# A change to a kernel

A Trainium2 kernel in raw Bass. Each change is traced through the code before it is run; then its result is given, and at the end why.

## The inputs

From the reference program:

~~~python
D_MODEL = 1024
BATCH = 1
SEQ = 256
DEPTH = 2
HEAD_DIM = 64
ROPE_DIM = HEAD_DIM // 4
ROPE_THETA = 500000.0
NORM_EPS = 1e-6
Q_BLOCK = 128
SCALE = HEAD_DIM ** -0.5
NEG = -1e30
FORCE = 1e9
NSA_HEADS = 5
CMP_BLOCK = 32
CMP_STRIDE = 16
CMP_HIDDEN = 128
SLC_BLOCK = 64
SLC_TOPN = 16
WIN = 512
DSA_HEADS = 5
IDX_HEADS = 8
IDX_DIM = 32
IDX_ROPE_DIM = IDX_DIM // 4
DSA_TOPK_MAX = 256
DIL_PAIRS = ((128, 1), (512, 4), (2048, 16))
DIL_HEADS_PER_GROUP = 2
DIL_HEADS = len(DIL_PAIRS) * DIL_HEADS_PER_GROUP
DIL_KEYS = DIL_PAIRS[0][0] // DIL_PAIRS[0][1] + 1
D_MIX = (NSA_HEADS + DSA_HEADS + DIL_HEADS) * HEAD_DIM
D_FF = 2816
CONV_WIDTH = 3
IN_SPLITS = (
    NSA_HEADS * HEAD_DIM,
    HEAD_DIM, HEAD_DIM,
    HEAD_DIM, HEAD_DIM,
    HEAD_DIM, HEAD_DIM,
    3 * NSA_HEADS,
    DSA_HEADS * HEAD_DIM, HEAD_DIM, HEAD_DIM,
    IDX_HEADS * IDX_DIM, IDX_DIM, IDX_HEADS,
    DIL_HEADS * HEAD_DIM, DIL_HEADS * HEAD_DIM, DIL_HEADS * HEAD_DIM,
)
DEPTH_2 = 1
def setup_inputs(seed=0):
    out = dict(first_inputs(seed))
    for name, value in second_inputs(seed + 1).items():
        if name != "x":
            out[name + "_2"] = value
    return out
def setup_inputs(seed=0):
    import zlib
    import numpy as np
    out = dict(_drawn_inputs(seed))
    spreads = {}
    factors = {'cmp_pos': 4.847,
     'conv_b': 3.905,
     'lru_b_a_2': 64.0,
     'lru_b_x_2': 52.181,
     'hgrn_norm_2': 3.982,
     'lru_conv_b_2': 4.097}
    for name, (base, spread) in spreads.items():
        noise = np.random.default_rng([zlib.crc32(name.encode()), seed]).standard_normal(out[name].shape)
        drawn = base * np.exp(spread * noise) if base else spread * noise
        out[name] = jnp.asarray(drawn.astype(out[name].dtype))
    for name, factor in factors.items():
        out[name] = (out[name] * factor).astype(out[name].dtype)
    return out
~~~

## The kernel

This version passes the check below. Parts that the changes do not touch are left out, as marked.

~~~python
from contextlib import ExitStack
from itertools import zip_longest
import numpy as np
import concourse.bass as bass
from concourse import mybir
F32 = mybir.dt.float32
F32R = mybir.dt.float32r
BF16 = mybir.dt.bfloat16
ALU = mybir.AluOpType
ACT = mybir.ActivationFunctionType
AX = mybir.AxisListType
D = 1024
L = 256
# ... lines 14 to 30 left out
def second_layout():
    at, n = {}, 0
    for name, w in (("lp", 8), ("lcw", 8), ("lcb", 2), ("psc", 2),
# ... lines 34 to 105 left out
    def wait_ge(self, sem, value):
        if self.seen.get(sem.name, 0) < value:
            self.e.wait_ge(sem, value)
            self.seen[sem.name] = value
# ... lines 110 to 114 left out
def program(nc, wst, prm, msk, prm2, gains, lvl, xt, x, out):
    ctx = ExitStack()
    with ctx:
# ... lines 118 to 132 left out
        hb2 = sb("hb2", [128, 8, 2, L], F32R)
        hh, hl = hb2[:, :, 0, :], hb2[:, :, 1, :]
# ... lines 135 to 145 left out
        E = sb("E", [128, 4, 512])
# ... lines 147 to 154 left out
        PB = [ctx.enter_context(nc.psum_tensor(f"pb{i}", [128, 512], F32)) for i in range(8)]
# ... lines 156 to 183 left out
        norm_of = {n: nscr[i % 2] for i, n in enumerate(
            [("n1", 0), ("n2", 0), ("n1", 1), ("n2", 1), "final", ("mp", 2), "post1", ("lp", 2), "post2"])}
# ... lines 186 to 203 left out
        hidden = E[:, 3, 0:256]
# ... lines 205 to 212 left out
        ks, qs = (E[:, i, :].rearrange("p (f q) -> p f q", f=2) for i in range(2))
        dd = [E[:, 2 + i, :].rearrange("p (f q) -> p f q", f=2) for i in range(2)]
# ... lines 215 to 223 left out
        ua, uu = (E[:, i, :].rearrange("p (f q) -> p f q", f=2) for i in range(2))
# ... lines 225 to 246 left out
        def merged_at(b):
            if b >= 2:
                return hh[:, 2 * b:2 * b + 2, :], hl[:, 2 * b:2 * b + 2, :]
            return (mg[:, 0, :, :], mg[:, 1, :, :]) if b else (gh[:, 0, :, :], gl[:, 0, :, :])
        def mixed_at(b):
            if b < 2:
                return gh[:, b, :, :], gl[:, b, :, :]
            return hh[:, 2 * b:2 * b + 2, :], hl[:, 2 * b:2 * b + 2, :]
# ... lines 255 to 273 left out
        (hi, squares, diag, hh_done, proj0, qk_a, gate_exp, relu, tanh_h, exped, pt_a, last_v, ce_turned, mix_hh, act,
         ff_low, ff_cc, ff_tanh, gh_done, gated, normed_a, sums_hi, tokens_hi) = act_all = signals(
            SQ, "hi squares diag hh_done proj0 qk_a gate_exp relu tanh_h exped pt_a last_v ce_turned mix_hh act "
                "ff_low ff_cc ff_tanh gh_done gated normed_a sums_hi tokens_hi")
        (lo_v, x_new, mean_sq, hl_done, proj1, roped, qk_v, zeroed, pos_done, scored, cmp_v, maxed, normed, selected,
         mix_hl, pt_v, dve, ff_sum, ff_conv, ff_glu, gl_done, level_w, picked, b_used, divisor, sums_lo, tokens_sum, tokens_lo,
         total) = dve_all = signals(
            VQ, "lo_v x_new mean_sq hl_done proj1 roped qk_v zeroed pos_done scored cmp_v maxed normed selected "
                "mix_hl pt_v dve ff_sum ff_conv ff_glu gl_done level_w picked b_used divisor sums_lo tokens_sum "
# ... lines 283 to 319 left out
        ups = [tile_at[2, "up", j, 0] for j in range(16)]
# ... lines 321 to 323 left out
        def split_slot(m):
            if m in ups:
                return nth[ups[ups.index(m) % 2]] % SPL
            if m == downs[15]:
                return split_slot(ups[14])
# ... lines 329 to 331 left out
        def slot_before(m):
            if m in ups[2:]:
                return ups[ups.index(m) - 2]
            if m == downs[15]:
                return ups[14]
# ... lines 337 to 396 left out
        def weights_at(j):
            i = 2 * (j // 2 % 3) + j % 2
            return E[:, i, :] if i < 4 else XN[:, 0, 512 * (i - 4):512 * (i - 4) + 512]
# ... lines 400 to 405 left out
            on_act = k == NS and (j % 2 or len(hs) == 1 and t == 0) or k == DI and t == 1 and j % 2
            return normed_a if on_act else normed
        def third(i):
            return (2 * THIRD - 2 + i, 0, 0), (2 * THIRD - 2 + i, 1, 1), (2 * THIRD + i, 0, 2)
        def segments(j):
            k, t, hs = jobs[j]
            return [(q, h) for h in hs for q in ((SL, WI) if k == NS else (k,))]
        def columns(j):
            return [segment(q, h, jobs[j][1])[0] for q, h in segments(j)]
        OUTB = {(0, 0): 4, (1, 0): 5, (0, 1): 0, (1, 1): 1}
        DOWNB = {(t, n): 4 + 2 * t + n for t in range(2) for n in range(2)}
        LAST_DOWN = (10, 10, 15)
        TURNB = {"n1": ((2, 3), (4, 5)), "n2": ((2, 3), (6, 7)), "mp": ((2, 3), (0, 1)), "lp": ((2, 3), (4, 5))}
        def squared(n, t, h):
            if n[0] == "mp":
                return E[:, 2 + t, :] if h else XN[:, 1, 512 * t:512 * t + 512]
            if n[0] == "lp":
                return E[:, 2 + t, :] if h else rl[:, t, :]
            return XN[:, t, 512 * h:512 * h + 512]
        def stream_ready(n, t, h):
            name, l = n
            if name == "n2":
                return x_new[("out", l), t, h]
            if name == "lp":
                return x_new["post1", t, h]
            return x_new[("down", l - 1), t, h] if l else (s_x, 16)
        def last_down(l, t, n):
            m = tile_at[l, "down", LAST_DOWN[l], 0]
# ... lines 434 to 439 stand in the diff
            x1, x2 = view[:, :, :, 0:r2], view[:, :, :, r2:2 * r2]
            tb = [w[:, 0:n].rearrange("p (t h r) -> p t h r", t=2, r=r2) for w in room]
            def tab(name):
                return par(name).rearrange("p (t r) -> p t r", t=2).unsqueeze(2).broadcast_to([128, 2, nh, r2])
            e.tensor_tensor(tb[0], x1, tab(cos), ALU.mult)
            e.tensor_tensor(tb[1], x2, tab(sin), ALU.mult)
            e.tensor_tensor(tb[2], x2, tab(cos), ALU.mult)
            e.tensor_tensor(tb[3], x1, tab(sin), ALU.mult).then_inc(*step())
            q.wait_ge(*q.prev)
            e.tensor_tensor(x1, tb[0], tb[1], ALU.subtract)
            e.tensor_tensor(x2, tb[2], tb[3], ALU.add).then_inc(*done)
        def tensor_program(e):
            q = TQ
            free = [None] * 8
            def bank_free(b):
                if free[b] is not None:
                    q.wait_ge(*free[b])
            def weights_ready(m):
                q.wait_ge(*hi[m])
                for low in lows(m):
                    q.wait_ge(*low)
            def keep_warm(bank, *widths):
                q.wait_ge(*dve["warm"])
                bank_free(bank)
                for w in widths:
                    mm = e.matmul(PB[bank][:, 0:w], PT[:, 1, 0:128], PT[:, 1, 0:w], start=True, stop=True)
                mm.then_inc(*warm_mm())
            def cleared(*banks):
                q.wait_ge(*zero_g["sums"])
                for b in banks:
                    bank_free(b)
                    e.matmul(PB[b][:, :], PT[:, 1, 0:128], PT[:, 1, :], start=True, stop=False)
            def turn_half(n, h, *ts):
                for t in ts:
                    q.wait_ge(*stream_ready(n, t, h))
                    for i in range(4):
                        b = TURNB[n[0]][h][i // 2]
                        if t == 0 and i % 2 == 0:
                            bank_free(b)
# ... lines 479 to 481 left out
                        if t and i % 2:
                            mm.then_inc(*turned(n, 2 * h + i // 2))
                            free[b] = hl_done[n, k]
            def tokens_half(m, t, bank, k0, first, last, ready, high_first=None, between=None,
                            source=lambda k: (hh[:, k, :], hl[:, k, :]), ks=(0, 1, 2, 3)):
                wh, wl = (w.rearrange("p (k c) -> p k c", k=4) for w in parts(m))
                s, o = slice(t * 128, t * 128 + 128), PB[bank][:, :]
                weights_ready(m)
                if first:
                    bank_free(bank)
                for k in ks:
                    high, low = source(k0 + k)
                    if not high_first:
                        q.wait_ge(*ready[k0 + k])
# ... lines 496 to 498 left out
                    mm = e.matmul(o, high[:, s], wl[:, k, :], start=False, stop=False)
# ... lines 500 to 503 left out
                for k in range(4) if high_first else ():
                    q.wait_ge(*ready[k0 + k])
# ... lines 506 to 508 left out
            def very_first(m, banks, ready):
                wh, wl = (w.rearrange("p (k c) -> p k c", k=4) for w in parts(m))
                for pair in range(2):
                    for t in range(2):
                        s, o = slice(128 * t, 128 * t + 128), PB[banks[t]][:, :]
                        bank_free(banks[t])
                        for k in (2 * pair, 2 * pair + 1):
                            q.wait_ge(*(hi[m] if k == 3 else hi["quarter", k]))
                            q.wait_ge(*ready[k])
                            e.matmul(o, hh[:, k, s], wh[:, k, :], start=k == 0, stop=False)
                            e.matmul(o, hl[:, k, s], wh[:, k, :], start=False, stop=False)
                for t in range(2):
                    s, o = slice(128 * t, 128 * t + 128), PB[banks[t]][:, :]
                    for k in range(4):
                        q.wait_ge(*(lo_v[m] if k == 3 else lo_v["quarter", k]))
                        mm = e.matmul(o, hh[:, k, s], wl[:, k, :], start=False, stop=False)
                    mm.then_inc(*(used(m) if t else half_used(m)))
            def weights_high_first(m, banks, k0, pieces, ready):
                wh, wl = (w.rearrange("p (k c) -> p k c", k=4) for w in parts(m))
                for t in range(2):
                    s, o = slice(128 * t, 128 * t + 128), PB[banks[t]][:, :]
                    for k in range(4):
                        q.wait_ge(*pieces[k // 2])
                        q.wait_ge(*ready[k0 + k])
                        e.matmul(o, hh[:, k0 + k, s], wh[:, k, :], start=False, stop=False)
                        e.matmul(o, hl[:, k0 + k, s], wh[:, k, :], start=False, stop=False)
                q.wait_ge(*lo_of(m)[m])
                for t in range(2):
                    s, o = slice(128 * t, 128 * t + 128), PB[banks[t]][:, :]
                    for k in range(4):
                        mm = e.matmul(o, hh[:, k0 + k, s], wl[:, k, :], start=False, stop=k == 3)
                    mm.then_inc(*(used(m) if t else half_used(m)))
            def by_tokens(m, banks, k0, first, last, ready, **source):
                for t in range(2):
                    tokens_half(m, t, banks[t], k0, first, last, ready, **source)
            def features(m, bank, j, k0, k1, ready):
                wh, wl = (w.rearrange("p (k c) -> p k c", k=8) for w in parts(m))
                if k0 == 0 and j == 0:
                    weights_ready(m)
                    bank_free(bank)
                o = PB[bank][:, j * L:j * L + L]
                s = slice(j * 128, j * 128 + 128)
                for k in range(k0, k1):
                    q.wait_ge(*ready[k])
                    e.matmul(o, wh[:, k, s], hh[:, k, :], start=k == 0, stop=False)
                    e.matmul(o, wh[:, k, s], hl[:, k, :], start=False, stop=False)
                    mm = e.matmul(o, wl[:, k, s], hh[:, k, :], start=False, stop=k == 7)
                if k1 == 8:
                    mm.then_inc(*(used(m) if j else half_used(m)))
            def features_high_first(m, bank, ready, high):
                wh, wl = (w.rearrange("p (k c) -> p k c", k=8) for w in parts(m))
                weights_ready(m)
                bank_free(bank)
                o = PB[bank][:, 0:L]
                for k in range(8):
                    q.wait_ge(*high[k // 2])
                    e.matmul(o, wh[:, k, 0:128], hh[:, k, :], start=k == 0, stop=False)
                    e.matmul(o, wl[:, k, 0:128], hh[:, k, :], start=False, stop=False)
                for k in range(8):
                    q.wait_ge(*ready[k])
                    mm = e.matmul(o, wh[:, k, 0:128], hl[:, k, :], start=False, stop=k == 7)
                mm.then_inc(*half_used(m))
            def by_features(m, bank, ready):
                for j in range(2):
                    features(m, bank, j, 0, 8, ready)
            def wide_features(m, bank, j, k0, k1, ready):
                wh, wl = (w.rearrange("p (k c) -> p k c", k=8) for w in parts(m))
                if k0 == 0:
                    if j == 0:
                        weights_ready(m)
                    bank_free(bank)
                s = slice(j * 128, j * 128 + 128)
                both, high = PB[bank][:, :], PB[bank][:, 0:L]
                for k in range(k0, min(k1, 7)):
                    q.wait_ge(*ready[k])
                    e.matmul(both, wh[:, k, s], hb2[:, k, :, :].rearrange("p i q -> p (i q)"), start=k == 0, stop=False)
                    e.matmul(high, wl[:, k, s], hh[:, k, :], start=False, stop=False)
                if k1 == 8:
                    q.wait_ge(*ready[7])
                    e.matmul(high, wl[:, 7, s], hh[:, 7, :], start=False, stop=False)
                    mm = e.matmul(both, wh[:, 7, s], hb2[:, 7, :, :].rearrange("p i q -> p (i q)"), start=False, stop=True)
                    mm.then_inc(*(used(m) if j else half_used(m)))
            def wide_by_k(m, banks, ready, high):
                behind = 2
                wh, wl = (w.rearrange("p (k c) -> p k c", k=8) for w in parts(m))
                blocks = [(slice(j * 128, j * 128 + 128), PB[banks[j]]) for j in range(2)]
                weights_ready(m)
                for i in range(8 + behind):
                    if i < 8:
                        q.wait_ge(*high[i])
                        for s, b in blocks:
                            e.matmul(b[:, 0:L], wl[:, i, s], hh[:, i, :], start=False, stop=False)
                    k = i - behind
                    if k >= 0:
                        q.wait_ge(*ready[k])
                        for j, (s, b) in enumerate(blocks):
                            mm = e.matmul(b[:, :], wh[:, k, s], hb2[:, k, :, :].rearrange("p i q -> p (i q)"), start=False,
                                          stop=k == 7)
                            if k == 7:
                                mm.then_inc(*(used(m) if j else half_used(m)))
            def wide(m, banks, ready):
                wh, wl = (w.rearrange("p (k c) -> p k c", k=8) for w in parts(m))
                blocks = [(slice(j * 128, j * 128 + 128), PB[banks[j]]) for j in range(2)]
                q.wait_ge(*hi[m])
                for (s, b), bank in zip(blocks, banks):
                    bank_free(bank)
                    for k in range(7):
                        q.wait_ge(*ready[k])
                        e.matmul(b[:, :], wh[:, k, s], hb2[:, k, :, :].rearrange("p i q -> p (i q)"), start=k == 0, stop=False)
                q.wait_ge(*ready[7])
                q.wait_ge(*lo_of(m)[m])
                for s, b in blocks:
                    for k in range(8):
                        e.matmul(b[:, 0:L], wl[:, k, s], hh[:, k, :], start=False, stop=False)
# ... lines 623 to 641 stand in the diff
                wh, wl = (w.rearrange("p (k c) -> p k c", k=4) for w in parts(m))
                sh, sl = (w.rearrange("p (k c) -> p k c", k=3) for w in sums_parts(j))
                ah, al = (g[:, j % 2, :, :].rearrange("p f (t q) -> p t f q", t=2) for g in (gh, gl))
                th_, tl_ = (g[j % 2].rearrange("p (i q) -> p i q", i=4) for g in (tokens_high, tokens_low))
                pair = {1: (ah[:, 0, 0, :], al[:, 0, 0, :], wh[:, 0, :], wl[:, 0, :]),
                        2: (ah[:, 0, 1, :], al[:, 0, 1, :], wh[:, 1, :], wl[:, 1, :]),
                        4: (ah[:, 1, 1, :], al[:, 1, 1, :], wh[:, 2, :], wl[:, 2, :]),
                        3: (th_[:, 3, :], tl_[:, 3, :], wh[:, 3, :], wl[:, 3, :]),
                        5: (th_[:, 1, :], tl_[:, 1, :], sh[:, 0, :], sl[:, 0, :]),
                        6: (th_[:, 2, :], tl_[:, 2, :], sh[:, 1, :], sl[:, 1, :]),
                        7: (th_[:, 0, :], tl_[:, 0, :], sh[:, 2, :], sl[:, 2, :])}
                for n in names:
                    if n in (1, 2, 4):
                        weights_ready(m)
                        q.wait_ge(*gl_done[m])
                    else:
                        q.wait_ge(*tokens_lo[j])
                    if n in (5, 6):
                        q.wait_ge(*sums_lo[j])
                    if n == 7:
                        q.wait_ge(*sums_lo_g[j])
                    if j == 15 and n in (4, 3):
                        q.wait_ge(*right_lo_g[15])
                    b = PRODUCTB[n]
                    if j == 0:
                        bank_free(b)
                    o, (high, low, w_high, w_low) = PB[b][:, :], pair[n]
# ... lines 669 to 675 left out
            def down(m, j, last):
                wh, wl = (w.rearrange("p (k c) -> p k c", k=2) for w in parts(m))
                weights_ready(m)
                q.wait_ge(*gl_done[m])
                if j == 0:
                    for b in range(4, 8):
                        bank_free(b)
                for t in range(2):
                    s = slice(128 * t, 128 * t + 128)
                    for k in range(2):
                        ah, al = gh[:, j % 2, k, s], gl[:, j % 2, k, s]
                        for n in range(2):
# ... lines 688 to 690 left out
                            e.matmul(o, ah, wl[:, k, c], start=False, stop=False)
                            mm = e.matmul(o, al, wh[:, k, c], start=False, stop=last and k == 1)
                    mm.then_inc(*(used(m) if t else half_used(m)))
            def down_quarter(l, t, n):
                j = LAST_DOWN[l]
                m = tile_at[l, "down", j, 0]
                wh, wl = (w.rearrange("p (k c) -> p k c", k=2) for w in parts(m))
# ... lines 698 to 700 left out
                for k in range(2):
                    e.matmul(o, gh[:, j % 2, k, s], wh[:, k, c], start=False, stop=False)
                    e.matmul(o, gh[:, j % 2, k, s], wl[:, k, c], start=False, stop=False)
                    mm = e.matmul(o, gl[:, j % 2, k, s], wh[:, k, c], start=False, stop=k == 1)
                mm.then_inc(*(used(m) if t and n else half_used(m, t, n)))
                if l < 2:
                    free[DOWNB[t, n]] = x_new[("down", l), t, n]
            def spread_scales(n, bank):
                l = n[1]
                q.wait_ge(*ones_set[min(l, 1)])
                bank_free(bank)
# ... lines 712 to 715 left out
                free[bank] = dve[l, "spread"]
            def layer(l):
# ... lines 718 to 720 left out
                def project(b, k, banks):
                    by_tokens(tile_at[l, "in", b, k], banks, 4 * k, k == 0, k == 1, n1)
                    if k:
                        free[banks[0]], free[banks[1]] = proj(l, b, 0), proj(l, b, 1)
# ... lines 725 to 727 left out
                def transposed(first, last):
                    q.wait_ge(s_ident, 16)
                    for n in range(first, last + 1):
                        b = PAIRB[n]
                        bank_free(b)
# ... lines 733 to 736 left out
                        free[b] = qk(l, n)
                def indexer(t):
# ... lines 739 to 741 left out
                    for h in range(4):
                        bank_free(4 + h)
# ... lines 744 to 749 left out
                    for h in range(4):
                        free[4 + h] = relu[l, t, h]
                def compress():
                    q.wait_ge(*pos_done[l])
                    q.wait_ge(*zeroed["PT"])
                    bank_free(4)
# ... lines 756 to 770 left out
                else:
# ... lines 772 to 774 left out
                    free[0], free[1] = proj(l, 0, 0), proj(l, 0, 1)
# ... lines 776 to 804 left out
                for j in range(11):
# ... lines 806 to 809 left out
                    free[0], free[1], free[2], free[3] = (ff_sum[l, j, i] for i in range(4))
# ... lines 811 to 815 left out
            def attention(l, transposed, evicted):
                n1 = [hl_done[("n1", l), k] for k in range(8)]
                mix = [mix_hl[l, k // 2] for k in range(8)]
                def part(b, k, t, ks=(0, 1, 2, 3)):
                    tokens_half(tile_at[l, "in", b, k], t, 6 + t, 4 * k, k == 0, k == 1, n1, ks=ks)
                    if k and ks[-1] == 3:
                        free[6 + t] = proj(l, b, t)
# ... lines 823 to 848 left out
                def scores(p):
                    js = halves_of(p)
                    q.wait_ge(s_msk, 16)
                    for j in js:
# ... lines 853 to 859 left out
                        bank_free(j % 2)
# ... lines 861 to 872 left out
                    for j in js:
                        free[j % 2] = exped[l, j]
                def turned(p):
                    for j in halves_of(p):
                        b, n = 2 + j % 2, len(segments(j)) * (jobs[j][1] + 1) * 128
                        q.wait_ge(*norm_done(j)[l, j])
                        bank_free(b)
# ... lines 880 to 882 left out
                        free[b] = pt_done(j)[l, j]
# ... lines 884 to 897 left out
                def values(p, *banks):
# ... lines 899 to 901 left out
                    for b in banks:
                        bank_free(b)
# ... lines 904 to 917 left out
                def keys_and_values():
# ... lines 919 to 923 left out
                    free[4] = cmp_v[l, "vbd"]
                def compressed_scores():
# ... lines 926 to 928 left out
                    bank_free(5)
# ... lines 930 to 934 left out
                    free[5] = cmp_v[l, "scores"]
                def compressed_turned():
                    q.wait_ge(*cmp_v[l, "softmax"])
                    bank_free(5)
# ... lines 939 to 941 left out
                    free[5] = ce_turned[l]
                def last_values():
# ... lines 944 to 946 left out
                    bank_free(7)
                    for k in range(8):
                        q.wait_ge(*n1[k])
                        for low in ((True, False) if k else (False, True)):
                            if low:
                                e.matmul(PB[7][0:64, 0:256], w[:, k, 0, :], hl[:, k, :], start=False, stop=False)
                            else:
                                mm = e.matmul(PB[7][:, 0:256], w[:, k, :, :].rearrange("p i c -> p (i c)"), hh[:, k, :],
                                              start=k == 0, stop=k == 7)
                    mm.then_inc(*used(m))
                def last_values_turned():
# ... lines 958 to 963 left out
                    free[7] = dve[l, "last values"]
# ... lines 965 to 1009 left out
                free[4], free[5] = mix_hl[l, 0], mix_hl[l, 1]
# ... lines 1011 to 1026 left out
                free[4], free[5], free[6], free[7] = (mix_hl[l, b] for b in range(4))
# ... lines 1028 to 1032 left out
                for b, bank in OUTB.items():
                    free[bank] = x_new[("out", l), b[0], b[1]]
                turn_half(("n2", l), 1, 0)
            def second_block():
# ... lines 1037 to 1042 left out
                for h in range(2):
                    for i in range(2):
                        free[TURNB["mp"][h][i]] = dve["scaled", 2 * h + i]
# ... lines 1046 to 1048 left out
                free[4], free[5] = dve["tokens", 0], dve["tokens", 1]
# ... lines 1050 to 1052 left out
                free[6] = dve["log f"]
                q.wait_ge(s_prm2, 16)
                def proj(j, bank, drained):
                    by_features(tile_at[2, "in", j, 0], bank, mp)
                    free[bank] = drained
                def level_products(i):
# ... lines 1059 to 1061 left out
                    bank_free(b)
# ... lines 1063 to 1069 left out
                    free[b] = picked[i, 1]
                def products(i):
# ... lines 1072 to 1074 left out
                    for f in range(2):
                        b = 4 + 2 * (i % 2) + f
                        bank_free(b)
# ... lines 1078 to 1082 left out
                        free[b] = picked[i, f]
                def chunks_between():
                    q.wait_ge(*level_w["between"])
                    for f in range(2):
                        bank_free(4 + f)
                        e.matmul(PB[4 + f][:, 0:256].rearrange("p (h q) -> p h q", h=2), W[1][:, f, 0:128],
                                 Z[0][:, :, f, 128:256], start=True, stop=True).then_inc(*mm_small("between", f))
                        free[4 + f] = act["between", f]
                def scan_values():
                    for t in range(2):
# ... lines 1093 to 1095 left out
                        bank_free(4 + t)
# ... lines 1097 to 1104 left out
                        free[4 + t] = dve["scan out", t]
                def scan_turned():
                    q.wait_ge(*dve["scan gated"])
                    bank_free(6)
# ... lines 1109 to 1114 left out
                    free[6] = gl_done["y", 3]
# ... lines 1116 to 1123 left out
                for i, name in enumerate(("wa", "wx")):
                    wm = par2(name).rearrange("p (f c) -> p f c", f=2)
                    q.wait_ge(*dve["lru conv"])
                    bank_free(6 + i)
# ... lines 1128 to 1130 left out
                    free[6 + i] = act[name]
# ... lines 1132 to 1134 left out
                def pool_mixed():
                    pw = par2("pw").rearrange("p (f c) -> p f c", f=2)
                    q.wait_ge(*dve["pool diff"])
                    bank_free(6)
# ... lines 1139 to 1141 left out
                    free[6] = act["pool out"]
                def gate(n, qq):
# ... lines 1144 to 1146 left out
                    if c:
                        for t in range(2):
                            free[banks[t]] = gated[n, half, t]
                def branch(n, half):
                    m = branch_tile(n, half)
                    c = 0 if n else 1024 * half
                    wh, wl = (w[:, c:c + 1024].rearrange("p (k c) -> p k c", k=2) for w in parts(m))
                    weights_ready(m)
                    q.wait_ge(*gl_done["y", n])
                    for t in range(2):
                        b, s = branch_bank(n, half, t), slice(128 * t, 128 * t + 128)
                        bank_free(b)
                        for kk in range(2):
                            e.matmul(PB[b][:, :], gh[:, n % 2, kk, s], wh[:, kk, :], start=kk == 0, stop=False)
                            e.matmul(PB[b][:, :], gh[:, n % 2, kk, s], wl[:, kk, :], start=False, stop=False)
# ... lines 1162 to 1164 left out
                        free[b] = b_used[n, half, t]
                def merged_turned(half):
                    for t in range(2):
                        q.wait_ge(*b_used[3, half, t, "sum"])
                        for i in range(4):
                            b, c = MERGEB[half][i // 2], 512 * half + 128 * i
                            if t == 0 and i % 2 == 0:
                                bank_free(b)
                            mm = e.transpose(PB[b][:, i % 2 * L + 128 * t:i % 2 * L + 128 * t + 128], MT[:, t, c:c + 128], ident)
                            if t and i % 2:
                                mm.then_inc(*mm_small("merged", 2 * half + i // 2))
                                free[b] = b_used["merged", 2 * half + i // 2]
                for n in range(4):
                    for half in range(2):
                        for qq in gates_of(n == 0, half):
                            gate(n, qq)
                            if n == 0 and qq == 0:
                                pool_mixed()
                            if deep:
                                step = deep.pop(0)
                                if step:
                                    step()
                            if n == 3 and qq == 2:
                                merged_turned(0)
                        branch(n, half)
                merged = [b_used["merged", k // 2] for k in range(8)]
                for k in range(2):
                    for n in range(2):
                        by_tokens(tile_at[2, "out", n, k], (4 + n, 6 + n), 4 * k, k == 0, k == 1, merged,
                                  source=lambda f: tuple(v[:, f % 2, :] for v in merged_at(f // 2)))
                        if k == n == 0:
                            merged_turned(1)
                for (t, n), b in DOWNB.items():
                    free[b] = b_used["post1", t, n]
                lp = [hl_done[("lp", 2), k] for k in range(8)]
                turn_half(("lp", 2), 0, 0)
                turn_half(("lp", 2), 1, 0)
                cleared(0, 1)
                turn_half(("lp", 2), 0, 1)
                turn_half(("lp", 2), 1, 1)
                wide_by_k(ups[0], (0, 1), lp, [hh_done[("lp", 2), "column", k] for k in range(8)])
# ... lines 1206 to 1216 stand in the diff
                quarter_products(15, 1, 2, 4, 6, 7, 5, 3)
            layer(0)
            layer(1)
            second_block()
        def scalar_program(e):
            q = SQ
            def split(m):
                if m is None:
                    return
                w = plan[m][5]
                q.wait_ge(*landed(m))
                if slot_before(m) is not None:
                    q.wait_ge(*used[slot_before(m)])
                if is_last(m):
                    e.activation(stacked(m)[:, :, 0, :], raw[:, m % RAW, 0:w].rearrange("p (k c) -> p k c", k=8),
                                 ACT.Copy).then_inc(*hi(m))
                elif in_halves(m):
                    for c, done in ((0, hi("half", m)), (CH // 2, hi(m))):
                        s = slice(c, c + CH // 2)
                        e.activation(whi[:, split_slot(m), s], raw[:, m % RAW, s], ACT.Copy).then_inc(*done)
                else:
                    e.activation(parts(m)[0][:, 0:w], raw[:, m % RAW, 0:w], ACT.Copy).then_inc(*hi(m))
            def ahead(*tile):
                split(two_on(*tile))
            def square(n, t, h):
                q.wait_ge(*stream_ready(n, t, h))
                e.activation(squared(n, t, h), X[:, t, 512 * h:512 * h + 512], ACT.Square, scale=1.0 / 32,
                             accum_out=norm_of[n][:, 2 * t + h:2 * t + h + 1]).then_inc(*squares(n, t, h))
# ... lines 1245 to 1247 left out
            def high_half(n, h, gain):
                q.wait_ge(s_prm, 16)
                for b in (2 * h, 2 * h + 1):
                    q.wait_ge(*turned[n, b])
                    for i in range(2):
                        k = 2 * b + i
                        a = e.activation(hh[:, k, :], PB[TURNB[n[0]][h][b % 2]][:, i * L:i * L + L], ACT.Copy,
                                         scale=gain[:, k:k + 1])
                        if n[0] == "lp":
                            a.then_inc(*hh_done(n, "column", k))
                    if n[0] != "lp":
# ... lines 1259 to 1265 left out
            def layer(l):
# ... lines 1267 to 1280 left out
                def indexer(t):
                    n = 128 * (t + 1)
                    q.wait_ge(*mm_idx[l, t])
                    for h in range(4):
# ... lines 1285 to 1288 left out
                        e.activation(rl[:, h % 2, 0:2 * n], PB[4 + h][:, 0:2 * n], ACT.Relu,
                                     scale=0.0625).then_inc(*relu(l, t, h))
                def high_laid(b):
                    q.wait_ge(s_first, 16)
                    q.wait_ge(s_xt[b // 2], 16)
                    for k in (2 * b, 2 * b + 1):
                        a = e.activation(hh[:, k, :], scaled[:, k, :], ACT.Copy, scale=par("n10")[:, k:k + 1])
# ... lines 1296 to 1359 left out
                for j in range(11):
                    ahead(l, "up", j, 0)
                    for i in range(2):
# ... lines 1363 to 1365 left out
                        e.activation(ua[:, i, :], PB[i][:, L:2 * L], ACT.Copy).then_inc(*ff_low(l, j, i))
# ... lines 1367 to 1369 left out
                    q.wait_ge(*ff_sum[l, j, "scaled"])
# ... lines 1371 to 1374 left out
                    if j:
                        q.wait_ge(*ff_glu[l, j - 1])
                    for i in range(2):
                        q.wait_ge(*(used if i else half_used)[tile_at[l, "up", 11 + j, 0]])
                        e.activation(uu[:, i, :], PB[2 + i][:, L:2 * L], ACT.Copy).then_inc(*ff_low(l, j, 2 + i))
# ... lines 1380 to 1383 left out
                    q.wait_ge(*ff_glu[l, j])
# ... lines 1385 to 1494 left out
            def post_square(n, t, c, done):
                q.wait_ge(*done(t, c))
                e.activation(E[:, 2 * t + c, :], PB[DOWNB[t, c]][:, :], ACT.Square, scale=1.0 / 32,
# ... lines 1498 to 1502 left out
            def second_block():
# ... lines 1504 to 1512 left out
                for b in range(4):
                    q.wait_ge(*dve["scaled", b])
                    q.wait_ge(*used[tile_at[2, "tok", 0, b // 2]])
                    e.activation(hh[:, 2 * b:2 * b + 2, :], scaled[:, 2 * b:2 * b + 2, :], ACT.Copy).then_inc(*hh_done("in", b))
# ... lines 1517 to 1662 left out
                            for t in range(2) if qq % 2 else ():
                                q.wait_ge(*(used if t else half_used)[tile_at[2, "gate", k, qq]])
                                if n >= 2:
                                    q.wait_ge(*(b_used[0, qq // 2, t] if n == 2 else b_used[1, qq // 2, t, "sum"]))
                                e.activation(GT[:, n % 2, t, 512 * (qq // 2):512 * (qq // 2) + 512],
                                             PB[gate_bank(n, qq // 2, t)][:, :], ACT.Tanh,
                                             scale=0.5).then_inc(*gated(n, qq // 2, t))
                            if gates_first:
                                going = next(deep, "end") != "end"
                        if n:
                            ahead(2, "branch", k, half)
                        if n == 1 and half:
                            q.wait_ge(*dve["lru out"])
                            keep_y(2, th[:, :, :])
                ahead(2, "out", 0, 0)
                merged_high(1)
                ahead(2, "out", 1, 0)
                ahead(2, "out", 0, 1)
                summed_by = lambda t, n: (used if t else half_used)[tile_at[2, "out", n, 1]]
                post_square("post1", 0, 0, summed_by)
                post_square("post1", 1, 0, summed_by)
                ahead(2, "out", 1, 1)
                post_square("post1", 0, 1, summed_by)
                post_square("post1", 1, 1, summed_by)
                n = ("lp", 2)
                high_half(n, 0, par2("lp"))
                high_half(n, 1, par2("lp"))
# ... lines 1690 to 1699 stand in the diff
                    e.activation(parts(downs[j])[0], raw[:, downs[j] % RAW, :], ACT.Copy).then_inc(*hi(downs[j]))
                def sums_high(j):
                    q.wait_ge(*summed_w[j])
                    q.wait_ge(*(used[downs[13]] if j == 15 else used[downs[j - 1]] if j else used[last_out]))
                    e.activation(sums_parts(j)[0], sums_at[j % 2], ACT.Copy).then_inc(*sums_hi(j))
                def features_high(j):
                    q.wait_ge(*ff_glu[2, j])
                    if j >= 2:
                        q.wait_ge(*used[downs[j - 2]])
                    e.activation(gh[:, j % 2, :, :], (cc, th)[j % 2][:, :, :], ACT.Copy).then_inc(*gh_done(downs[j]))
                    q.wait_ge(*tokens_sum[j])
                    e.activation(tokens_high[j % 2], token_sums, ACT.Copy).then_inc(*tokens_hi(j))
                quarters_high(0)
                square_half(n, 0)
                square_half(n, 1)
                for j in range(16):
                    if j > 1:
                        quarters_high(j - 1)
                    evict(j, 0)
                    if j:
                        features_high(j - 1)
                    if j == 15:
                        quarters_high(15)
                    if j:
                        sums_high(j - 1)
                    evict(j, 1)
                    if j < 14:
                        split(ups[j + 2])
# ... lines 1728 to 1734 stand in the diff
                    e.activation((E[:, 2, :], E[:, 3, :], rl[:, 0, :], rl[:, 1, :])[i], total_at[t, c], ACT.Square, scale=1.0 / 32,
                                 accum_out=norm_of["post2"][:, 2 * t + c:2 * t + c + 1]).then_inc(*squares("post2", t, c))
            q.wait_ge(*dve["half"])
            e.activation(nscr[1], half, ACT.Copy).then_inc(*act("first"))
            layer(0)
            layer(1)
            second_block()
        def vector_program(e):
            q = VQ
            def split(m):
                if m is None or on_pool(m):
                    return
                w = plan[m][5]
                q.wait_ge(*hi[m])
                if slot_before(m) is not None:
                    q.wait_ge(*used[slot_before(m)])
                s = slice(CH // 2 if low_shared(m) else 0, w)
                high, low = parts(m)
                e.tensor_tensor(low[:, s], raw[:, m % RAW, s], high[:, s].bitcast(F32), ALU.subtract).then_inc(*lo_v(m))
            def ahead(*tile):
                split(two_on(*tile))
            def mean(n, t):
                z = norm_of[n]
                e.scalar_tensor_tensor(z[:, 4 + t:5 + t], z[:, 2 * t:2 * t + 1], 1e-6, z[:, 2 * t + 1:2 * t + 2], ALU.add,
                                       ALU.add).then_inc(*mean_sq(n, t))
            def means(n):
# ... lines 1761 to 1764 left out
            def low_part(n, b, gain):
                q.wait_ge(*(hh_done[n, "column", 2 * b + 1] if n[0] == "lp" else hh_done[n, b]))
                for i in range(2):
                    k = 2 * b + i
                    e.scalar_tensor_tensor(hl[:, k, :], PB[TURNB[n[0]][b // 2][b % 2]][:, i * L:i * L + L], gain[:, k:k + 1],
                                           hh[:, k, :].bitcast(F32), ALU.mult, ALU.subtract).then_inc(*hl_done(n, k))
# ... lines 1771 to 1773 left out
            def summed(l, j, i, dst):
                if l < 2:
                    q.wait_ge(*ff_low[l, j, i])
                    e.tensor_tensor(dst, PB[i][:, 0:L], dst, ALU.add).then_inc(*ff_sum(l, j, i))
                    return
                q.wait_ge(*(used if i else half_used)[tile_at[l, "up", j, 0]])
                e.tensor_reduce(dst, PB[2 * (j % 2) + i][:, :].rearrange("p (h q) -> p q h", h=2), AX.X,
                                ALU.add).then_inc(*ff_sum(l, j, i))
# ... lines 1782 to 1819 left out
            def layer(l):
# ... lines 1821 to 1872 left out
                def low_laid(b):
                    q.wait_ge(*hh_done[n1, b])
                    for k in (2 * b, 2 * b + 1):
                        e.scalar_tensor_tensor(hl[:, k, :], scaled[:, k, :], par("n10")[:, k:k + 1],
                                               hh[:, k, :].bitcast(F32), ALU.mult, ALU.subtract).then_inc(*hl_done(n1, k))
# ... lines 1878 to 1932 left out
                e.memset(E[:, 0:2, 0:272], 0.0).then_inc(*dve(l, "E zero"))
                if l:
                    transposed(2)
                for c in range(2):
                    s = QT[64 * c:64 * c + 64, KCV, :]
                    q.wait_ge(*dve[l, "E zero"])
                    q.wait_ge(*qk_v[l, 2])
                    e.tensor_copy(E[0:64, c, 0:L], s)
                    v = e.tensor_copy(E[64:128, c, 0:L - 1], s[:, 1:L])
                v.then_inc(*dve(l, "E keys"))
                def positions():
                    q.wait_ge(*dve[l, "E keys"])
                    for c in range(2):
                        o = PT[:, c, 0:256].rearrange("p (j n) -> p j n", j=16)
                        for hf in range(2):
                            sap = E[:, c, 16 * hf:16 * hf + 256].rearrange("p (n j i) -> p i j n", n=16, j=8, i=2)[:, 0, :, :]
# ... lines 1949 to 2079 left out
                for j in range(11):
# ... lines 2081 to 2088 left out
                    e.tensor_tensor(ua, ua, spread_r.unsqueeze(1).broadcast_to([128, 2, L]),
                                    ALU.mult).then_inc(*ff_sum(l, j, "scaled"))
# ... lines 2091 to 2107 left out
                    e.scalar_tensor_tensor(th[:, :, :], th[:, :, :], 0.5, uu, ALU.mult, ALU.mult).then_inc(*ff_glu(l, j))
# ... lines 2109 to 2209 left out
            def second_block():
# ... lines 2211 to 2234 left out
                for t in range(2):
                    q.wait_ge(*mean_sq[n, t])
                    q.wait_ge(*dve["weighted", t])
                    e.scalar_tensor_tensor(zf[:, 4 + t:5 + t], z[:, 4 + t:5 + t], 1e-6, zf[:, 4 + t:5 + t], ALU.mult,
                                           ALU.add).then_inc(*mean_sq("both", t))
# ... lines 2240 to 2253 left out
                for b in range(4):
                    q.wait_ge(*dve["scaled", b])
                    q.wait_ge(*hh_done["in", b])
                    for k in (2 * b, 2 * b + 1):
                        e.tensor_tensor(hl[:, k, :], scaled[:, k, :], hh[:, k, :].bitcast(F32),
# ... lines 2259 to 2501 left out
                post_gain("post1", 1, 0, 32)
                for t in range(2):
                    q.wait_ge(*squares["post1", t, 1])
                    mean("post1", t)
                    post_gain("post1", t, 1, 32)
                    post_add("post1", t)
                n = ("lp", 2)
                low_half(n, 0, par2("lp"))
                low_half(n, 1, par2("lp"))
                ahead(2, "out", 1, 1)
                zl = norm_of[n]
                def input_scale():
                    means(n)
                    for t in range(2):
                        q.wait_ge(*mean_sq[n, t])
                        v = e.scalar_tensor_tensor(zl[:, 6 + t:7 + t], zl[:, 4 + t:5 + t], 1e-6, zl[:, 4 + t:5 + t],
                                                   ALU.mult, ALU.mult)
                    v.then_inc(*dve("lp"))
                def sums_low(j):
                    q.wait_ge(*sums_hi[j])
                    high, low = sums_parts(j)
                    e.tensor_tensor(low[:, 0:1024], sums_at[j % 2][:, 0:1024], high[:, 0:1024].bitcast(F32),
                                    ALU.subtract).then_inc(*sums_lo(j))
                def hidden_and_sums(j):
                    z = (cc, th)[j % 2][:, :, :]
                    for i in range(2):
# ... lines 2528 to 2536 stand in the diff
                        q.wait_ge(*tokens_lo[j - 1])
                    q.wait_ge(*ff_glu[2, j])
                    e.tensor_tensor(ts[:, 0:2, :], g[:, 0:2, :], g[:, 1:4:2, :], ALU.subtract).then_inc(*dve())
                    q.wait_ge(*q.prev)
                    e.tensor_tensor(ts[:, 2, :], ts[:, 0, :], g[:, 3, :], ALU.add).then_inc(*dve())
                    q.wait_ge(*q.prev)
                    e.tensor_tensor(ts[:, 3, :], ts[:, 2, :], g[:, 2, :], ALU.subtract).then_inc(*tokens_sum(j))
                def features_low(j):
                    m = downs[j]
                    q.wait_ge(*gh_done[m])
                    e.tensor_tensor(gl[:, j % 2, :, :], (cc, th)[j % 2][:, :, :], gh[:, j % 2, :, :].bitcast(F32),
                                    ALU.subtract).then_inc(*gl_done(m))
                    q.wait_ge(*tokens_hi[j])
                    e.tensor_tensor(tokens_low[j % 2], token_sums, tokens_high[j % 2].bitcast(F32),
                                    ALU.subtract).then_inc(*tokens_lo(j))
                split(downs[0])
                for j in range(16):
                    if j == 1:
                        input_scale()
                    if 0 < j < 15:
                        split(ups[j + 1])
                    if j > 1:
                        split(downs[j - 1])
                    if j:
                        features_low(j - 1)
                    if j == 15:
# ... lines 2563 to 2571 left out
                one, up, upper, side = E[:, 0, :], sums_at[0][:, 512:1024], sums_at[0][:, 1024:1536], E[:, 1, :]
# ... lines 2573 to 2588 left out
                for t in (1, 0):
# ... lines 2590 to 2593 left out
                    q.wait_ge(*dve["lp"])
# ... lines 2595 to 2611 left out
        def pool_program(e):
# ... lines 2613 to 2690 left out
            q.wait_ge(*ff_glu[1, 6])
# ... lines 2692 to 2695 left out
            for t in range(2):
                q.wait_ge(*mean_sq["both", t])
# ... lines 2698 to 2891 left out
def lay_second(inputs):
# ... lines 2893 to 2898 left out
    put("lp", g["norm_mlp_pre"].reshape(8, 128).T)
# ... lines 2900 to 2939 left out
~~~

## The check

Each version is built for the chip and then run in the instruction-level simulator with its race detector on. The run must end, and the outputs must be finite and agree with the reference within bounds. A version can fail by a data race, a semaphore race, a deadlock, NaN or inf, wrong values, a read of memory that it has not written, or a refusal by the build. The simulator fills memory that was never written with NaN and refuses most reads of bytes that still belong to an earlier tile.

## Change 1, to the kernel above

~~~diff
--- before.py
+++ after.py
@@ -434,6 +434,8 @@
             return used[m] if t and n else half_used[m, t, n]
         def up_bank(j, i):
             return (0, 1)[i] if j == 0 else (2, 0)[i] if j == 1 else 0
+        def up_half(j, i):
+            return PB[up_bank(j, i)][:, 0:L] if j else PB[up_bank(j, i)][:, :]
         def rope(e, q, room, step, done, c0, nh, hd, r2, cos, sin):
             n = 2 * nh * r2
             view = P[:, :, c0:c0 + nh * hd].rearrange("p t (h d) -> p t h d", d=hd)
@@ -623,19 +625,18 @@
                 for j, (s, b) in enumerate(blocks):
                     mm = e.matmul(b[:, :], wh[:, 7, s], hb2[:, 7, :, :].rearrange("p i q -> p (i q)"), start=False, stop=True)
                     mm.then_inc(*(used(m) if j else half_used(m)))
-            def wide_block(m, i, bank, ready):
+            def narrow_block(j, i):
+                m = ups[j]
                 wh, wl = (w.rearrange("p (k c) -> p k c", k=8) for w in parts(m))
-                s, b = slice(128 * i, 128 * i + 128), PB[bank]
+                s, b = slice(128 * i, 128 * i + 128), up_half(j, i)
                 q.wait_ge(*hi[m])
-                bank_free(bank)
-                for k in range(7):
-                    q.wait_ge(*ready[k])
-                    e.matmul(b[:, :], wh[:, k, s], hb2[:, k, :, :].rearrange("p i q -> p (i q)"), start=k == 0, stop=False)
-                q.wait_ge(*ready[7])
+                bank_free(up_bank(j, i))
+                for k in range(8):
+                    e.matmul(b, wh[:, k, s], hh[:, k, :], start=k == 0, stop=False)
+                    e.matmul(b, wh[:, k, s], hl[:, k, :], start=False, stop=False)
                 q.wait_ge(*lo_of(m)[m])
                 for k in range(8):
-                    e.matmul(b[:, 0:L], wl[:, k, s], hh[:, k, :], start=False, stop=False)
-                mm = e.matmul(b[:, :], wh[:, 7, s], hb2[:, 7, :, :].rearrange("p i q -> p (i q)"), start=False, stop=True)
+                    mm = e.matmul(b, wl[:, k, s], hh[:, k, :], start=False, stop=k == 7)
                 mm.then_inc(*(used(m) if i else half_used(m)))
             def quarter_products(j, *names):
                 m = downs[j]
@@ -1206,11 +1207,11 @@
                 for i in range(2):
                     free[up_bank(0, i)] = ff_low[2, 0, i]
                 for j in range(1, 16):
-                    wide_block(ups[j], 0, up_bank(j, 0), lp)
+                    narrow_block(j, 0)
                     free[up_bank(j, 0)] = ff_low[2, j, 0]
                     if j > 1:
                         quarter_products(j - 2, 3, 5, 6, 7)
-                    wide_block(ups[j], 1, up_bank(j, 1), lp)
+                    narrow_block(j, 1)
                     free[up_bank(j, 1)] = ff_low[2, j, 1]
                     quarter_products(j - 1, 1, 2, 4)
                 quarter_products(14, 3, 5, 6, 7)
@@ -1690,10 +1691,11 @@
                 def evict(j, i):
                     q.wait_ge(*(used if i or not j else half_used)[ups[j]])
                     if j > 1:
-                        q.wait_ge(*ff_sum[2, j - 2])
+                        q.wait_ge(*ff_glu[2, j - 2])
                     elif j:
                         q.wait_ge(*squares[("lp", 2), 1, 1])
-                    e.activation(E[:, 2 * (j % 2) + i, :], PB[up_bank(j, i)][:, :], ACT.Copy).then_inc(*ff_low(2, j, i))
+                    e.activation(E[:, 2 * (j % 2) + i, 0:L if j else 2 * L], up_half(j, i),
+                                 ACT.Relu if j else ACT.Copy).then_inc(*ff_low(2, j, i))
                 def quarters_high(j):
                     q.wait_ge(*summed_w[j])
                     q.wait_ge(*used[slot_before(downs[j])])
@@ -1728,7 +1730,7 @@
                 sums_high(15)
                 features_high(15)
                 q.wait_ge(*product[1])
-                q.wait_ge(*ff_sum[2, 15])
+                q.wait_ge(*ff_glu[2, 15])
                 e.activation(E[:, 0, :], PB[PRODUCTB[1]][:, :], ACT.Copy).then_inc(*act("first product"))
                 for i, (t, c) in enumerate(((0, 0), (1, 0), (1, 1), (0, 1))):
                     q.wait_ge(*total[t, c])
@@ -2528,9 +2530,12 @@
                         q.wait_ge(*ff_low[2, j, i])
                     b = 2 * (j % 2)
                     both = E[:, b:b + 2, :].rearrange("p f (h q) -> p f h q", h=2)
-                    e.tensor_tensor(z, both[:, :, 0, :], both[:, :, 1, :], ALU.add).then_inc(*ff_sum(2, j))
-                    q.wait_ge(*ff_sum[2, j])
-                    e.scalar_tensor_tensor(z, z, 0.0, z, ALU.max, ALU.mult).then_inc(*ff_glu(2, j))
+                    if j:
+                        e.tensor_tensor(z, both[:, :, 0, :], both[:, :, 0, :], ALU.mult).then_inc(*ff_glu(2, j))
+                    else:
+                        e.tensor_tensor(z, both[:, :, 0, :], both[:, :, 1, :], ALU.add).then_inc(*ff_sum(2, j))
+                        q.wait_ge(*ff_sum[2, j])
+                        e.scalar_tensor_tensor(z, z, 0.0, z, ALU.max, ALU.mult).then_inc(*ff_glu(2, j))
                     g = z.rearrange("p f (t q) -> p (f t) q", t=2)
                     ts = token_sums.rearrange("p (i q) -> p i q", i=4)
                     if j:
~~~

### Trace

1. The hunks, in order.
- Hunk 1 adds `up_half(j, i)`: columns `0:L` of bank `up_bank(j, i)` for `j > 0`, the whole bank for `j == 0`.
- Hunk 2 replaces `wide_block` by `narrow_block`: 24 matmuls of 256 columns into `up_half`, reading `wh`, `wl`, `hh`, `hl`. The `ready[k]` waits go. `hi`, `lo_of`, `bank_free`, `used` and `half_used` stay.
- Hunk 3 changes the two calls for `j` in 1..15. The `free[...]` entries remain `ff_low[2, j, i]`.
- Hunk 4: `evict` waits on `ff_glu[2, j - 2]` instead of `ff_sum[2, j - 2]`. For `j > 0` it writes `E[:, 2*(j%2)+i, 0:256]` with `ACT.Relu`.
- Hunk 5: the "first product" copy into `E[:, 0, :]` waits on `ff_glu[2, 15]`.
- Hunk 6: for `j > 0`, one `tensor_tensor` multiply replaces the add and the max-multiply. `ff_sum(2, j)` is raised only for `j == 0`.

2. Does `narrow_block` form the same sum? Before, columns 0:256 held `wh·hh + wl·hh` and columns 256:512 held `wh·hl`, and VectorE added the halves. Now all three products accumulate over k = 0..7 in columns 0:256. The stationary `wh[:, k, s]` is 128×128, the moving `hh[:, k, :]` is 128×256, and the output is 128×256. The sum is the same up to fp32 rounding order.

3. Is the accumulation group well formed? The first matmul has `start=k == 0`, and the last has `stop=k == 7` in the `wl` loop. The Trainium skill, "PSUM — Partial Sum Buffer", says a starting matmul clears the written-bits of the whole bank on the quadrants it writes, and that a second start in the same bank and quadrant while a group is open there breaks the first group. The banks run as follows: j=1 uses bank 2 for i=0 and bank 0 for i=1, and j=2..15 use bank 0 for both i. Each group is issued whole before the next starts. `PRODUCTB` is left out. The up banks are unchanged, and the old block also started in them, so no new start lands in a product bank.

4. Do the dropped `ready[k]` waits leave `hh` or `hl` unordered? Earlier on the same queue, `wide_by_k(ups[0], (0, 1), lp, [...])` runs `q.wait_ge(*high[i])` for i = 0..7 and `q.wait_ge(*ready[k])` for k = 0..7, with `ready` being `lp`, that is `hl_done[("lp", 2), k]`. The printed `wait_ge` skips a wait when `self.seen` already holds that value. The removed waits therefore emitted no instruction. The direct reads of `hh` and `hl` are the bytes formerly read through `hb2`, and `features` already uses these F32R views as moving operands with 256 columns.

5. Is each bank free before it is rewritten?
- j=1, i=0: bank 2's `free` entry comes from `turn_half`, as before.
- j=1, i=1: bank 0 waits on `ff_low[2, 0, 0]`.
- j=2, i=0: bank 0 waits on `ff_low[2, 1, 1]`.
- j=8, i=1: bank 0 waits on `ff_low[2, 8, 0]`.
- j=15, i=1: bank 0 waits on `ff_low[2, 15, 0]`.

Each `ff_low` increment sits on the evicting activation itself. In the other direction, `evict` waits on `half_used` or `used`, which ride on the last matmul of the group. The Trainium skill, "TensorE: Matmul & The Clock Gate", states that matmuls start and end in program order, so that increment covers all 24. ScalarE reads only columns 0:256, which the group wrote.

6. Do the `evict` shapes match? `0:L if j else 2 * L` parses as a slice with upper bound `L if j else 2 * L`. For j=0 it is 512 columns against a whole bank, and for j>0 it is 256 against 256. The Trainium skill, "ScalarE: Activation LUTs", says relu and copy are in every table set, so no table is missing. `indexer` already runs `ACT.Relu` from PSUM into SBUF.

7. Can `evict` overwrite `E` while VectorE still reads it? `evict(j, i)` writes slot `2*(j%2)+i`, last read by `hidden_and_sums(j - 2)`.
- j=2: slots 0 and 1 were read by the add of j=0. The max-multiply follows `q.wait_ge(*ff_sum[2, j])` and raises `ff_glu(2, 0)`, so `ff_glu[2, 0]` lies after the read.
- j=3: slots 2 and 3 were read by the multiply that itself raises `ff_glu(2, 1)`.
- j=15: the wait is `ff_glu[2, 13]`, raised on the reading instruction.
- j=1: the wait on `squares[("lp", 2), 1, 1]` is kept.

The write-after-read is closed on every trip.

8. Does the later wait make a cycle? `features_high(j - 2)` is issued on ScalarE during trip j−1 and waits on `ff_glu[2, j - 2]`. For j=2, `features_high(0)` runs in trip 1. The new wait in `evict` is already met when trip j begins. In hunk 5, `features_high(15)` has just waited on `ff_glu[2, 15]`. The copy into `E[:, 0, :]` needs the readers of slot 0 done, and the last of them is the multiply of j=14, whose `ff_glu[2, 14]` was waited on in `features_high(14)`.

9. Is the new VectorE read written first and is the value right? `both[:, :, 0, :]` is columns 0:256 of slots b and b+1, which `evict(j, 0)` and `evict(j, 1)` write, and `q.wait_ge(*ff_low[2, j, i])` precedes it for both i. Columns 256:512 are no longer read for j>0. The old value was `max(z, 0) * z`, which equals `relu(z)²`, the new value. Both inputs are SBUF and start at partition 0, so they share a quadrant.

10. Does the multiply overwrite `z` too early? `z = (cc, th)[j % 2]` was last read for j−2 by three parties.
- ScalarE's `gh` copy in `features_high(j - 2)`.
- VectorE's `features_low(j - 2)`.
- The `ts` instructions of trip j−2.

The old add was the first writer of `z` after the `ff_low` waits, and the multiply takes the same position behind the same waits. The removed `q.wait_ge(*ff_sum[2, j])` came after that first write and guarded only the in-place step, which is gone. The following `ts` reads of `g` still sit behind `q.wait_ge(*ff_glu[2, j])`, so the same-engine read-after-write has its semaphore. `ts` reuse keeps its `tokens_lo[j - 1]` wait.

11. Does any wait on a removed `ff_sum(2, j)` survive? The two printed ScalarE users are both changed. `free[...] = ff_sum[l, j, i]` and `ff_sum[l, j, "scaled"]` carry three keys and lie in `layer(l)` for l = 0, 1. The code of `signals` is left out, and waits look values up by key, so fewer increments leave no printed count wrong. The left-out part of the vector tail and the pool program cannot be traced. The printed tail names `E[:, 0, :]`, which the "first product" copy writes across all 512 columns, and `E[:, 1, :]`. All 512 columns of slot 1 were written by `evict(0, 1)`.

12. No printed line yields a fault. The sums match, the groups are well formed, and the removed waits were either redundant or guarded a removed instruction. The riskiest new access is the Relu write into `E[:, 2*(j%2)+i, 0:256]` against the multiply of trip j−2 that now reads it. It is closed by `q.wait_ge(*ff_glu[2, j - 2])`. The version is expected to pass.

Verdict before the run: it passes the check (chance of passing: 88 in 100).

### Result

The version passed the check. It also gave the right result on a Trainium2 chip.

## Why change 1 passed

A near version failed with a data race:

~~~text
PsumBankConflict: PSUM bank conflict (core 0): Activation READ(pb0) and the earlier PE WRITE(pb0) both use PSUM bank 0, partitions 0-31, and nothing orders them: the earlier instruction is PE instruction #4472 and engine Activation is only synchronized with PE instructions through #4452.
Prior Instruction I-5311 :  PE Matmult out=[dt.float32@pb0_set+256:[[512, 128], [1, 256]]] in=[dt.float32r@hb2_set+1536:[[4096, 128], [1, 256]], dt.float32r@wlo_set+4992:[[6144, 128], [1, 128]]] start_tensor_calc=False stop_tensor_calc=False tile_size=(128, 128) tile_position=(0, 0) 
[cut]
~~~

From that version to this one:

~~~diff
--- before.py
+++ after.py
@@ -434,7 +434,7 @@
             return used[m] if t and n else half_used[m, t, n]
         def up_bank(j, i):
-            return i if j == 0 else 0
+            return (0, 1)[i] if j == 0 else (2, 0)[i] if j == 1 else 0
         def up_half(j, i):
-            return PB[up_bank(j, i)][:, L * i:L * i + L] if j else PB[up_bank(j, i)][:, :]
+            return PB[up_bank(j, i)][:, 0:L] if j else PB[up_bank(j, i)][:, :]
         def rope(e, q, room, step, done, c0, nh, hd, r2, cos, sin):
             n = 2 * nh * r2
@@ -631,5 +631,5 @@
                 s, b = slice(128 * i, 128 * i + 128), up_half(j, i)
                 q.wait_ge(*hi[m])
-                q.wait_ge(*ff_low[2, j - 1, i])
+                bank_free(up_bank(j, i))
                 for k in range(8):
                     e.matmul(b, wh[:, k, s], hh[:, k, :], start=k == 0, stop=False)
@@ -1209,7 +1209,9 @@
                 for j in range(1, 16):
                     narrow_block(j, 0)
+                    free[up_bank(j, 0)] = ff_low[2, j, 0]
                     if j > 1:
                         quarter_products(j - 2, 3, 5, 6, 7)
                     narrow_block(j, 1)
+                    free[up_bank(j, 1)] = ff_low[2, j, 1]
                     quarter_products(j - 1, 1, 2, 4)
                 quarter_products(14, 3, 5, 6, 7)
~~~

The tightest place is PSUM bank 0, which for j = 2 to 15 takes both blocks of every trip. Each `narrow_block` now fills only 256 of 512 columns, so two blocks would fit side by side. The rule is in the Trainium skill, "PSUM — Partial Sum Buffer": two engines on one bank and quadrant collide even at disjoint columns, so the guard goes by bank, not by address.

This version keeps that guard. `bank_free(up_bank(j, i))` waits on the entry set by `free[up_bank(j, 0)] = ff_low[2, j, 0]` or its twin for block 1, so TensorE enters a bank only after the eviction before it has finished.

The near version placed block i at `L * i:L * i + L` of bank 0 and waited only on `ff_low[2, j - 1, i]`, for j > 1 the last reader of the same columns. Block 1 could then write columns 256:512 while `evict(j, 0)`, released by `half_used`, read columns 0:256. The message fits: I-5311 writes `pb0_set+256` from `hb2_set` and `wlo_set`, and ScalarE is synchronized through #4452 only, not #4472. The message does not name the reader, but the count fixes it. `hb2_set+1536` is `hh[:, 3, :]` (3 × 512), so #4472 is the `wl` matmul of k = 3, the 20th matmul of block 1, and #4452 lies 20 back, just before that block. Of the printed ScalarE reads of bank 0, only `evict(j, 0)` is unordered against block 1. No chip run of the near version is shown; the skill measures such collisions as an error with wrong reads.

The trace in hindsight. Step 5 decided it: it followed bank 0 through `free` and `bank_free`, trip by trip, with `ff_low` on the evicting activation. It did not state that disjoint columns of one bank also collide, and step 12 ranked the write into `E` riskiest, while the near version broke on the bank.

Step 7 lists one earlier user of the `E` slots at j=2; `squared` also writes `E[:, 2 + t, :]`, which only trip 1 meets, behind the kept `squares` wait.

Step 3 rested on the left-out `PRODUCTB`; step 11 on the left-out `signals`, vector tail and pool program. The pass settles both: no wait on a removed `ff_sum(2, j)` blocked the run.

To carry over. When a change narrows a matmul output to part of a PSUM bank in raw Bass, check that TensorE's wait covers the last ScalarE or VectorE reader of the whole bank, not only of the same columns.
